# A change to a kernel

A Trainium2 kernel in raw Bass. Each change is traced through the code before it is run; then its result is given, and at the end why.

## The inputs

From the reference program:

~~~python
D_MODEL = 1024
BATCH = 1
SEQ = 256
DEPTH = 2
DEC_BATCH = 1
DEC_SEQ = 1024
PAST_LEN = 512
GRID_W = 64
DN_DK = 128
DN_DV = 128
DN_HEADS = (D_MODEL // 2) // DN_DV
DN_WIDTH = DN_HEADS * DN_DV
DN_CHUNK = 64
CONV_W = 3
SC_GROUPS = 4
SC_WIDTH = D_MODEL // 4
FO_GROUPS = 4
FO_GROUP_W = (D_MODEL // 4) // FO_GROUPS
FO_WIDTH = FO_GROUPS * FO_GROUP_W
D_MIX = DN_WIDTH + SC_WIDTH + FO_WIDTH
IN_SPLITS = (3 * DN_WIDTH, DN_WIDTH, DN_HEADS, DN_HEADS, DN_HEADS, DN_HEADS,
             SC_WIDTH, SC_WIDTH, SC_WIDTH, FO_WIDTH)
D_IN = sum(IN_SPLITS)
N_EXPERTS = 16
EC_CAPACITY = 2
D_EXPERT = 1024
N_MOD = 6
RMS_EPS = 1e-6
POS_BASE = 10000.0
kernel_name = 'hybrid_deltanet_conv_fourier_ec_diffusion_step'
_drawn_inputs = setup_inputs
def setup_inputs(seed: int = 0) -> dict:
    key = jax.random.key(seed)
    ks = jax.random.split(key, 24)
    f32 = jnp.float32
    nrm = lambda k, shape, s: jax.random.normal(k, shape, f32) * s
    dt = jnp.exp(jax.random.uniform(ks[11], (DEPTH, 2, DN_HEADS), f32,
                                    minval=math.log(1e-3), maxval=math.log(1e-1)))
    return {
        'x_prompt': nrm(ks[0], (BATCH, SEQ, D_MODEL), 1.0),
        'x_sample': nrm(ks[1], (DEC_BATCH, DEC_SEQ, D_MODEL), 1.0),
        'state_delta': nrm(ks[2], (DEC_BATCH, DEPTH, 2, DN_HEADS, DN_DK, DN_DV), DN_DK ** -0.5),
        'c': nrm(ks[3], (DEC_BATCH, D_MODEL), 1.0),
        'c_ctx': nrm(ks[4], (D_MODEL,), 1.0),
        'w_ada': nrm(ks[5], (DEPTH, D_MODEL, N_MOD * D_MODEL), 0.5 * D_MODEL ** -0.5),
        'b_ada': nrm(ks[6], (DEPTH, N_MOD * D_MODEL), 0.02),
        'norm1_w': 1.0 + nrm(ks[7], (DEPTH, D_MODEL), 0.02),
        'norm2_w': 1.0 + nrm(ks[8], (DEPTH, D_MODEL), 0.02),
        'w_in': nrm(ks[9], (DEPTH, D_MODEL, D_IN), D_MODEL ** -0.5),
        'dn_conv_w': nrm(ks[10], (DEPTH, CONV_W, 3 * DN_WIDTH), CONV_W ** -0.5),
        'dn_a_log': jnp.log(jax.random.uniform(ks[12], (DEPTH, 2, DN_HEADS), f32, minval=1.0, maxval=16.0)),
        'dn_dt_bias': jnp.log(jnp.expm1(dt)),
        'dn_norm_w': 1.0 + nrm(ks[13], (DEPTH, DN_DV), 0.02),
        'sc_conv_w': nrm(ks[14], (DEPTH, CONV_W, SC_WIDTH), CONV_W ** -0.5),
        'w_out': nrm(ks[15], (DEPTH, D_MIX, D_MODEL), D_MIX ** -0.5),
        'w_router': nrm(ks[16], (DEPTH, D_MODEL, N_EXPERTS), D_MODEL ** -0.5),
        'w_gate': nrm(ks[17], (DEPTH, N_EXPERTS, D_MODEL, D_EXPERT), D_MODEL ** -0.5),
        'w_up': nrm(ks[18], (DEPTH, N_EXPERTS, D_MODEL, D_EXPERT), D_MODEL ** -0.5),
        'w_down': nrm(ks[19], (DEPTH, N_EXPERTS, D_EXPERT, D_MODEL), D_EXPERT ** -0.5),
        'final_norm_w': 1.0 + nrm(ks[20], (D_MODEL,), 0.02),
    }
def setup_inputs(seed=0):
    import zlib
    import numpy as np
    out = dict(_drawn_inputs(seed))
    spreads = {}
    factors = {'state_delta': 5.7, 'norm2_w': 6.567, 'dn_norm_w': 8.0, 'final_norm_w': 2.945}
    for name, (base, spread) in spreads.items():
        noise = np.random.default_rng([zlib.crc32(name.encode()), seed]).standard_normal(out[name].shape)
        drawn = base * np.exp(spread * noise) if base else spread * noise
        out[name] = jnp.asarray(drawn.astype(out[name].dtype))
    for name, factor in factors.items():
        out[name] = (out[name] * factor).astype(out[name].dtype)
    return out
~~~

## The kernel

This version passes the check below. Parts that the changes do not touch are left out, as marked.

~~~python
from contextlib import ExitStack
import concourse.bass as bass
from concourse import mybir
F32 = mybir.dt.float32
BF16 = mybir.dt.bfloat16
U32 = mybir.dt.uint32
I32 = mybir.dt.int32
ALU = mybir.AluOpType
ACT = mybir.ActivationFunctionType
AX = mybir.AxisListType
ds = bass.ds
P = 128
D = 1024
# ... lines 14 to 24 left out
CAPL, CAPC = 2 * LAT // EXPERTS, 2 * CTX // EXPERTS
# ... lines 26 to 28 left out
BANK = 512
# ... lines 30 to 37 left out
def trunk(nc, x_prompt, x_sample, state_delta, c, c_ctx, w_ada, b_ada, norm1_w, norm2_w, w_in, dn_conv_w,
# ... lines 39 to 43 left out
    with ExitStack() as ctx:
# ... lines 45 to 52 left out
        area = sb("area", [P, 19200])
# ... lines 54 to 98 left out
        g1b = sb("g1b", [P, 2, D])
        crow = g1b[0:16, 0, 0:P]
        modrow = g1b[:].rearrange("p s d -> p (s d)")
        cum_rows = g1b[0:32 + T, 1, 0:P]
# ... lines 103 to 133 left out
        xf = [area[:, 1024 * t:1024 * t + 1024] for t in range(T)]
        x0 = [ring[:, at:at + 1024] for at in range(10240, 15360, 1024)]
        x0 += [area[:, at:at + 1024] for at in (2560, 3584, 4608, 8960, 9984)]
        x1 = [area[:, 1024 * t:1024 * t + 1024] for t in range(T)]
        xn1 = [area[:, at:at + 1024] for at in (10240, 11264)]
        squares1 = area[:, 12288:13312]
        xn0 = [area[:, at:at + 1024] for at in (*range(11008, 19200, 1024), 0, 1024)]
        wo = [area[:, at:at + 4096].rearrange("p (k c) -> p k c", k=KT) for at in (6144, 10240)]
        wo_end = ring[:, 9216:9728]
        LISTS, LHALF = 80, LAT // 2
        affs = area[:, 14336:14336 + 4 * LISTS].rearrange("p (j e) -> p j e", j=4)
        work = area[0:LISTS, 14848:14848 + LHALF]
        tv = area[0:LISTS, 15360:15360 + CAPL]
        ti = area[0:LISTS, 15488:15488 + CAPL].bitcast(U32)
        tf = area[0:LISTS, 15616:15616 + CAPL]
        tr = area[0:LISTS, 15744:15744 + CAPL]
        first_token = area[0:LISTS, 15872:15873]
        lists = area[:, 15904:15904 + 2 * LISTS].rearrange("p (i e) -> p i e", i=2)
        in_first = area[:, 16128:16128 + EXPERTS]
        merged = area[:, 16160:16160 + EXPERTS]
        square = area[:, 17664:18688]
        diag2 = [area[:, at:at + 1024].rearrange("p (k n) -> p k n", k=KT) for at in (6144, 7168)]
        xeL = [area[:, 1024 * i:1024 * i + 1024] for i in range(2)]
        QUARTERS, QW = P // CAPC, D // (P // CAPC)
        xeC = [area[:, 2048 + QW * i:2048 + QW * i + QW] for i in range(2)]
        xeT = [area[:, 4608 + 1280 * i:5888 + 1280 * i].rearrange("p (k n) -> p k n", k=KT) for i in range(2)]
        hid = area[:, 7168:8448].rearrange("p (k n) -> p k n", k=KT)
        yeL = [area[:, 8448 + 1024 * i:9472 + 1024 * i] for i in range(2)]
        yeC = [area[:, 10496 + QW * i:10496 + QW * i + QW] for i in range(2)]
        sg = area[:, 11008:11328].rearrange("p (b n) -> p b n", b=2)
        HK = KT // 2
        LOW, HIGH = slice(0, 64), slice(64, P)
        down = [ring[:, 4096 * i:4096 * i + 4096].rearrange("p (k f) -> p k f", k=KT) for i in (4, 5)]
        down11, down21 = down[0][:, 0:HK], down[0][:, HK:KT]
        down12, down22 = down[1][:, 0:HK], down[1][:, HK:KT]
        down_t1, down_t2, down_t4 = (x.rearrange("p (k f) -> p k f", k=HK) for x in (
            chain[:].rearrange("p a b n -> p (a b n)"), area[:, 2560:4608], area[:, 11328:13376]))
        down_t3 = down12
        hid_sums = LM[:].rearrange("p c n -> p (c n)")
        hid_s1, hid_s2, hid_s3, hid_s4 = (hid_sums[:, 256 * i:256 * i + 256].rearrange("p (k n) -> p k n", k=HK) for i in range(4))
# ... lines 174 to 180 stand in the diff
        GATE_ROWS = ps[:, 7 * BANK:8 * BANK]
        FILL = [ps[:, 3 * BANK:4 * BANK], ps[:, 7 * BANK:8 * BANK]]
        SETS = [(0, 4), (8, 10), (4, 8)]
        GRAM = [ps[:, 0:1024], ps[:, 2 * BANK:3 * BANK], ps[:, 4 * BANK:6 * BANK]]
        BACK = [ps[:, bank * BANK:(bank + 1) * BANK] for bank in (0, 2, 4)]
        PROD = [ps[:, bank * BANK:(bank + 1) * BANK] for bank in (1, 6, 5)]
        diag = [area[:, at:at + 1024].rearrange("p (k n) -> p k n", k=KT) for at in (4096, 5120)]
        bank6_low, bank6_high = ps[LOW, 6 * BANK:7 * BANK], ps[HIGH, 6 * BANK:7 * BANK]
        part6, part4 = ps[LOW, 7 * BANK:8 * BANK], ps[HIGH, 7 * BANK:8 * BANK]
        part2_low, part2_high = ps[LOW, 5 * BANK:5 * BANK + QW], ps[HIGH, 5 * BANK:5 * BANK + QW]
        part1, part5 = bank6_low, bank6_high
        part3, part7 = bank6_low, bank6_high
        def chunks(ap):
            return ap.rearrange("p (c n) -> p c n", n=P)
        def spread(col, n):
            return col.unsqueeze(len(col.shape)).to_broadcast(list(col.shape) + [n])
        def over(mat, n):
            return mat.unsqueeze(1).to_broadcast([P, n, P])
        local = []
        def lsem(name):
            s = sem(name)
            local.append(s)
            return s
        stored = lsem("stored")
        dve_step, pool_step = lsem("dve_step"), lsem("pool_step")
        shared = [lsem(f"phase_count{i}") for i in range(28)]
        (consts_in, pos_in, cond_ps, cond_ready, ada0_ps, row_pos_ps, pos_added, vectors_ps,
         vectors_ready, mod_rows_ready, mod_cols_ps) = shared[0:11]
        ada0_in, cond_zero = shared[11:15], shared[15]
        (gate_weights_in, xn_ready, x_squares, xnT_ps, hT_dve, hT_act, inv_ms, inv_rms, gate_rows_ps, gate_rows_sb) = (
            shared[16:24] + shared[26:28])
        row_pos_sb, mod_ready = lsem("row_pos_sb"), lsem("mod_ready")
        (states_in, o_ms, o_rms, o_normed, oT_ps, conv_done, kv_ps, qk_squares, square_sums_ps, key_scaled,
         vtok_ps, silu_done, key_square_ready, key_norm_ready, vtok_ready, state_ready, floor_ready, exponents_ready,
         betas_ready, key_scale_ready, decay_ready, gram_ps, decayed, u_ready, d_ready, qk_masked) = shared[0:26]
        (tables_in, w_out_in, branch_ps, channel_dft_ps, position_dft_ps, g1_ps, branch_act,
         channel_dft_sb, middle_tap, g1_ready, sine_ready, branch_dve, diag_ready, halves_folded) = shared[0:14]
        (mix_ps, x2T_ps, logits_ps, aff_rows_ps, lists_ps, mix_gated, x2_normed, aff_ready, h2_dve,
         h2_act, x2_squares, x2_inv_ms, x2_inv_rms, logits_exp, logits_max, mix_added, lists_ready,
         first_token_set, diag2_ready, g2_ps, logit_rows_ps, logit_rows_sb) = shared[0:20] + shared[22:24]
# ... lines 221 to 244 left out
        ring_landed = [sem(f"ring_landed{i}") for i in range(6)]
        ring_free = [sem(f"ring_free{i}") for i in range(6)]
        epoch = []
        for b in range(2):
            e = {n: sem(f"{n}{b}") for n in (
# ... lines 250 to 252 left out
                "ye_ps", "ye_sb",
# ... lines 254 to 258 left out
        sums = [dict(zip(("combined", "hid_summed", "part_sb", "lat_added"), shared[4 * b:4 * b + 4])) for b in range(2)]
# ... lines 260 to 338 left out
        def _(sp):
            def load_ring(slot, e):
# ... lines 341 to 343 left out
                sp.dma_start(ring[:, 4096 * slot:4096 * slot + 4096].rearrange("p (k f) -> p k f", k=KT),
                             src).then_inc(ring_landed[slot], 16)
# ... lines 346 to 498 left out
            sp.dma_start(g1b[:, 0, :], final_norm_w.rearrange("(a d) -> a d", a=1).to_broadcast([P, D])
# ... lines 500 to 507 left out
        def _(pe):
# ... lines 509 to 545 left out
            for l in range(DEPTH):
# ... lines 547 to 919 left out
                for j in range(QUARTERS):
                    last = mm(ps[CAPC * j:CAPC * j + CAPC, 4 * BANK:4 * BANK + QW], ones[:, 0:CAPC],
# ... lines 922 to 935 left out
                        last = transposes(ps[:, 2 * BANK + P * half:2 * BANK + P * half + P],
                                          xeC[b][:, P * half:P * half + P])
                    last.then_inc(E["xe_ps"], 1)
                def slot(i):
                    return ring[:, 4096 * i:4096 * i + 4096].rearrange("p (k f) -> p k f", k=KT)
                def arrived(i):
                    pe.wait_ge(ring_landed[i], 16)
                    pe.sem_clear(ring_landed[i])
                gather_T(0)
                with nc.Fori(0, EXPERTS // 2, engines=(mybir.EngineType.PE,), hint_back_edge=True) as i:
                    for b in range(2):
                        E = epoch[b]
                        pe.wait_ge(E["xe_sb"], 10)
                        for m in range(KT):
                            half = m // 4
                            if m % 4 == 0:
                                arrived(2 * half)
                                arrived(2 * half + 1)
                            if m >= 2:
                                pe.wait_ge(E["hid_sb"], m - 1)
                            for i in range(2):
                                at = (4 + m % 2) * BANK + CAP * i
                                for k in range(KT):
                                    last = mm(ps[:, at:at + CAP], slot(2 * half + i)[:, k, P * (m % 4):P * (m % 4) + P],
                                              xeT[b][:, k, :], start=(k == 0), stop=(k == KT - 1))
                            last.then_inc(E["gu_ps"], 1)
                            if m == 0:
                                pe.wait_ge(epoch[1 - b]["ye_sb"], 2)
                                if l + 1 < DEPTH:
                                    pe.wait_ge(epoch[1 - b]["ada_out"], 1)
                                pe.sem_inc(ep_arrive[1 - b], 1)
                        pe.wait_ge(ep_go[1 - b]["pe"], 1)
                        pe.sem_clear(ep_go[1 - b]["pe"])
                        gather_T(1 - b)
                        pe.wait_ge(E["hid_sb"], KT)
                        def products(*parts):
                            for k in range(HK):
                                for dst, left, right in parts:
                                    last = mm(dst, left[:, k], right[:, k], start=(k == 0), stop=(k == HK - 1))
                            last.then_inc(E["ye_ps"], 1)
# ... lines 976 to 981 stand in the diff
                        pe.wait_ge(sums[b]["hid_summed"], 2)
# ... lines 983 to 991 stand in the diff
                                at = QW * (j % 2)
                                tokens = hid_ctx[:, k - HK] if k >= HK and j >= 2 else hid[:, k, CAPL:CAP]
                                last = mm(ps[CAPC * j:CAPC * j + CAPC, 3 * BANK:3 * BANK + QW], tokens,
                                          down[j // 2][:, k, at:at + QW], start=(k == 0), stop=(k == KT - 1))
                        last.then_inc(E["ye_ps"], 1)
                        if l + 1 < DEPTH:
                            pe.wait_ge(E["ada_sum"], 2)
                            pe.wait_ge(epoch[1 - b]["xe_sb"], 10)
                            for i in range(2):
                                last = mm(ps[:, 2 * BANK + 256 + i:2 * BANK + 257 + i], ada_moe[2][:, 2 * b + i, :],
                                          ones[:, 0:1], start=True, stop=True)
                            last.then_inc(E["ada_ps"], 1)
                meet(pe, "pe")
        @block.scalar
        def _(act):
            f = nc.scalar.activation
            act.wait_ge(cond_ps, 1)
            act.wait_ge(cond_zero, 2)
            f(cond32[:, :, 0:2], ps[:, 0:16].rearrange("p (s k) -> p k s", s=2), ACT.Silu).then_inc(cond_ready, 1)
            for t in range(LT):
                act.wait_ge(row_pos_ps, t + 1)
                f(xn0[t][:, 0:512], ps[:, (5, 7)[t % 2] * BANK:(6, 8)[t % 2] * BANK], ACT.Copy).then_inc(row_pos_sb, 1)
            def mod_rows(j):
                act.wait_ge(ada0_ps, j + 1)
                f(modrow[:, 512 * j:512 * j + 512], ps[:, (1 + j) * BANK:(2 + j) * BANK], ACT.Copy).then_inc(mod_rows_ready, 1)
            def first_rms(t):
                if t < LT:
                    act.wait_ge(pos_added, 2 * (t + 1))
                else:
                    act.wait_ge(tile_in[t], 16)
                f(xn0[t], x0[t], ACT.Square, accum_out=small[:, t:t + 1]).then_inc(x_squares, 1)
                act.wait_ge(inv_ms, t + 1)
                f(small[:, 10 + t:11 + t], small[:, 10 + t:11 + t], ACT.Sqrt).then_inc(inv_rms, 1)
            mod_rows(0)
            mod_rows(1)
            first_rms(0)
            first_rms(1)
            mod_rows(2)
            first_rms(2)
            first_rms(3)
# ... lines 1032 to 1035 left out
            for l in range(DEPTH):
                for t in range(T + 1):
# ... lines 1038 to 1054 left out
                    if t - 1 in GATE_TILES[0:2] or t == T:
# ... lines 1056 to 1058 left out
                        f(gate_rows[:, a:b], GATE_ROWS[:, 0:b - a], ACT.Copy).then_inc(gate_rows_sb, 1)
# ... lines 1060 to 1070 left out
                with act.Fori(0, HEADS) as h:
# ... lines 1072 to 1080 left out
                    for j in range(3):
# ... lines 1082 to 1085 left out
                        else:
                            silu(j - 1)
                            if j == 2:
# ... lines 1089 to 1093 left out
                                f(square_rows, FILL[0][:, 0:3 * P], ACT.Copy).then_inc(square_rows_sb, 1)
# ... lines 1095 to 1102 left out
                        f(spare[j], PAB[1 - j % 2], ACT.Copy, scale=hcw[:, 3 + j:4 + j]).then_inc(conv0, 1)
                        if j == 1:
                            act.wait_ge(ada_rows_ps, 1)
                            f(ada_rows[:, 0], FILL[0], ACT.Copy).then_inc(ada_rows_sb, 1)
                    silu(2)
                    for g, (a, b) in enumerate(SETS):
                        act.wait_ge(mt_ps, g + 1)
                        f(LM[:, a:b], chunks(PROD[g])[:, 0:b - a], ACT.Copy).then_inc(lm_ready, 1)
                    act.wait_ge(key_norm_ready, 1)
                    for g, (a, b) in enumerate(SETS):
                        act.wait_ge(vtok_ps, g + 1)
                        for cc in range(a, b):
                            last = f(vtok[:, cc], chunks(BACK[g])[:, cc - a], ACT.Copy, scale=key_norm[:, cc:cc + 1])
# ... lines 1116 to 1119 left out
                    for i in range(6):
                        for g, (a, b) in enumerate(SETS):
                            act.wait_ge(prod_ps, 3 * i + g + 1)
                            f(PP[:, a:b], chunks(PROD[g])[:, 0:b - a], ACT.Copy).then_inc(prod_sb, 1)
                        for g, (a, b) in enumerate(SETS[0:3 if i < 5 else 0]):
                            act.wait_ge(back_ps, 3 * i + g + 1)
                            f(RS[:, a:b], chunks(BACK[g])[:, 0:b - a], ACT.Copy).then_inc(back_sb, 1)
                        if i == 0:
                            silu_z(0)
                        elif i < 4:
                            act.wait_ge(fill_ps, (2, 4, 5)[i - 1])
                            n = min(4, T - 4 * i + 4)
                            f(ktok[:, 4 * i - 4:4 * i - 4 + n], chunks(FILL[(i - 1) % 2])[:, 0:n], ACT.Copy).then_inc(fill_out, 1)
# ... lines 1133 to 1138 left out
                    f(ada_rows[:, 1], FILL[0], ACT.Copy).then_inc(ada_rows_sb, 1)
                    act.wait_ge(key_scaled, 2)
                    complete = []
                    for stp, live in SCAN:
                        for n, x, cc in live:
# ... lines 1144 to 1146 left out
                            f(chain[:, x, 3], XB(x)[:, 2 * P:3 * P], ACT.Copy, scale=hs[:, Q_KEND, x % 2, cc:cc + 1]
                              ).then_inc(vnew_sb, 1)
                            f(chain[:, x, 2], XB(x)[:, 2 * P:3 * P], ACT.Copy, scale=hs[:, Q_NB, x % 2, cc:cc + 1]
# ... lines 1150 to 1156 left out
                for t in range(2):
# ... lines 1158 to 1163 left out
                    f(spare[0], PAB[1], ACT.Copy).then_inc(branch_act, 1)
                    act.wait_ge(branch_dve, 2 * t + 1)
                    f(spare[2], spare[1], ACT.Copy, scale=cols[:, R_SCC + 2 + t:R_SCC + 3 + t]).then_inc(middle_tap, 1)
                    act.wait_ge(branch_ps, 4 * t + 3)
                    act.sem_inc(hw_free[1], 1)
                    f(spare[4 + t], PAB[0], ACT.Copy).then_inc(branch_act, 1)
                for n in range(4):
# ... lines 1171 to 1173 left out
                    if late:
                        f(YF(t)[0:1, HT, 0:P], dst[0:1, 512:512 + P], ACT.Copy)
                        f(YF(t)[:, LT:T], dst[:, 0:512].rearrange("p (c n) -> p c n", n=256), ACT.Copy
                          ).then_inc(channel_dft_sb, 1)
                    else:
                        f(YF(t)[:, 0:HT], dst.rearrange("p (c n) -> p c n", n=256), ACT.Copy).then_inc(channel_dft_sb, 1)
                for i in range(2):
                    act.wait_ge(g1_ps, i + 1)
                    f(g1b[:, i, :], ps[:, 6 * BANK:8 * BANK], ACT.Copy).then_inc(g1_ready, 1)
                for t in range(2):
                    act.wait_ge(position_dft_ps, 3 * t + 1)
                    f(sine_part(t), ps[:, (5, 1)[t] * BANK:(6, 2)[t] * BANK], ACT.Copy).then_inc(sine_ready, 1)
# ... lines 1186 to 1190 left out
                for i in range(T):
# ... lines 1192 to 1201 left out
                    f(small[:, 10 + i:11 + i], small[:, 10 + i:11 + i], ACT.Sqrt).then_inc(x2_inv_rms, 1)
                    if s:
                        act.wait_ge(x2_inv_rms, i + 1)
                        f(xn[i % 2], xt[i % 2], ACT.Copy, scale=small[:, 10 + i:11 + i]).then_inc(x2_normed, 1)
                    act.wait_ge(x2T_ps, i + 1)
                    if i >= 2:
                        act.wait_ge(logit_rows_ps, i - 1)
                    for k in range(KT if s else 4):
                        f(h2T[i % 2][:, k, :], ps[:, 4 * BANK + P * k:4 * BANK + P * k + P], ACT.Identity,
                          scale=A2[:, k, s:s + 1], bias=mod[:, SH2 + k, s:s + 1]).then_inc(h2_act, 1)
                    act.wait_ge(logit_rows_ps, i + 1)
                    if i >= 1:
                        act.wait_ge(logits_ps, i)
                    f(logit_rows, ps[:, 6 * BANK:6 * BANK + P], ACT.Copy).then_inc(logit_rows_sb, 1)
                softmax_exp(T - 1)
                act.wait_ge(g2_ps, 1)
                act.wait_ge(mix_gated, T)
                f(g1b[:, 0, :], ps[:, 2 * BANK:4 * BANK], ACT.Copy)
                f(g1b[:, 1, 0:QW], ps[:, 4 * BANK:4 * BANK + QW], ACT.Copy)
                meet(act, "act")
                def modulate(b):
                    E = epoch[b]
                    act.wait_ge(E["xe_ps"], 1)
                    for k in range(4):
                        f(xeT[b][:, k, 0:CAPL], ps[:, P * k:P * k + P], ACT.Identity, scale=A2[:, k, 0:1],
                          bias=mod[:, SH2 + k, 0:1]).then_inc(E["xe_sb"], 1)
                modulate(0)
                with act.Fori(0, EXPERTS // 2):
                    for b in range(2):
                        E = epoch[b]
                        for m in range(KT):
                            act.wait_ge(E["gu_ps"], m + 1)
                            if m % 4 == 3:
                                act.sem_inc(ring_free[m // 4 * 2], 1)
                                act.sem_inc(ring_free[m // 4 * 2 + 1], 1)
                            if m >= 2:
                                act.wait_ge(E["hid_sb"], m - 1)
                            f(sg[:, m % 2], ps[:, (4 + m % 2) * BANK:(4 + m % 2) * BANK + CAP], ACT.Silu
                              ).then_inc(E["gate_sb"], 1)
                        act.wait_ge(ep_go[1 - b]["act"], 1)
# ... lines 1242 to 1255 stand in the diff
                act.wait_ge(tile_in[t], 16)
                if t >= 1:
                    act.wait_ge(y_squares, t)
                f(area[:, 1024 * T:1024 * T + 1024], xf[t], ACT.Square, accum_out=small[:, t:t + 1]).then_inc(y_squares, 1)
                act.wait_ge(y_inv_ms, t + 1)
                f(small[:, 10 + t:11 + t], small[:, 10 + t:11 + t], ACT.Sqrt).then_inc(y_inv_rms, 1)
        @block.vector
        def _(dve):
            v = nc.vector
            step, gate_step = Steps(dve, dve_step), Steps(dve, gate_dve)
            v.memset(w48[:], 0.0).then_inc(cond_zero, 1)
            v.memset(cond32[:], 0.0).then_inc(cond_zero, 1)
            dve.wait_ge(consts_in, 48)
            dve.wait_ge(pos_in, 64)
            def add_pos(t):
                dve.wait_ge(tile_in[t], 16)
                dve.wait_ge(row_pos_sb, t + 1)
                v.tensor_tensor(x0[t][:, 0:512], x0[t][:, 0:512], xn0[t][:, 0:512], ALU.add).then_inc(pos_added, 1)
                v.tensor_tensor(x0[t][:, 512:1024], x0[t][:, 512:1024], col_pos, ALU.add).then_inc(pos_added, 1)
            def first_norm(t):
                dve.wait_ge(x_squares, t + 1)
                step(v.tensor_scalar(small[:, 10 + t:11 + t], small[:, t:t + 1], 1.0 / D, EPS, ALU.mult, ALU.add))
                v.reciprocal(small[:, 10 + t:11 + t], small[:, 10 + t:11 + t]).then_inc(inv_ms, 1)
                dve.wait_ge(inv_rms, t + 1)
                v.tensor_scalar(xn0[t], x0[t], small[:, 10 + t:11 + t], None, ALU.mult).then_inc(xn_ready, 1)
            add_pos(0)
            add_pos(1)
            first_norm(0)
            add_pos(2)
            first_norm(1)
            add_pos(3)
            first_norm(2)
            add_pos(4)
            first_norm(3)
            add_pos(5)
            first_norm(4)
            first_norm(5)
            dve.wait_ge(vectors_ps, 1)
            v.tensor_copy(allcols[:], ps[:, 5 * BANK:5 * BANK + 2 * P].rearrange("p (l n) -> p l n", l=2)[:, :, 0:ROWS]
                          ).then_inc(vectors_ready, 1)
# ... lines 1296 to 1299 left out
            for l in range(DEPTH):
# ... lines 1301 to 1339 left out
                gate_step(v.tensor_tensor(gate_neg, gate_gc, gate_neg, ALU.subtract))
# ... lines 1341 to 1349 left out
                with dve.Fori(0, HEADS) as h:
# ... lines 1351 to 1356 left out
                    for j in range(3):
                        if j == 1:
# ... lines 1359 to 1363 left out
                            v.tensor_tensor(hs[:, Q_END], gate_total, hs[:, Q_GC], ALU.subtract).then_inc(gate_sums, 1)
# ... lines 1365 to 1441 left out
                    for stp, live in SCAN:
                        for n, x, cc in live:
                            dve.wait_ge(ks_ps, n + 1)
                            v.scalar_tensor_tensor(out=chain[:, x, 1], in0=XA(x)[:, 0:P],
                                                   scalar=hs[:, Q_EG, x % 2, cc:cc + 1], in1=vtok[:, cc],
                                                   op0=ALU.mult, op1=ALU.subtract).then_inc(vprime, 1)
# ... lines 1448 to 1486 left out
                for t in range(2):
# ... lines 1488 to 1507 left out
                    v.tensor_tensor(folded(t, 1)[:, 1:half], u[:, 1:half], u[:, LAT - 1:half:-1], ALU.subtract
                                    ).then_inc(halves_folded, 1)
                for t in range(2):
# ... lines 1511 to 1515 left out
                    v.tensor_tensor(out[:, LAT // 2 + 1:LAT][:, ::-1], cosine[:, 1:], sine_part(t)[:, 1:], ALU.subtract)
# ... lines 1517 to 1528 left out
                def gate_mix(i):
# ... lines 1530 to 1534 left out
                    v.tensor_tensor(xn[b], ps[:, 2 * b * BANK:2 * b * BANK + D], g1b[:, int(i >= LT), :], ALU.mult
# ... lines 1536 to 1596 left out
                    v.tensor_scalar(tf[64:LISTS, CAPC * j:CAPC * j + CAPC], tf[64:LISTS, found], float(QUARTERS), float(j),
                                    ALU.mult, ALU.add)
                step(v.tensor_scalar(tf[64:LISTS, found], tf[64:LISTS, found], float(QUARTERS), float(QUARTERS - 1),
                                     ALU.mult, ALU.add))
                for src in (tv, tf):
                    step(v.tensor_copy(tr[32:48], src[32:48, ::-1]))
                    step(v.tensor_copy(src[32:48], tr[32:48]))
                v.memset(merged, 0.0).then_inc(lists_ready, 1)
                dve.wait_ge(lists_ps, 1)
                step(v.tensor_copy(lists, ps[:, 0:2 * LISTS].rearrange("p (i e) -> p i e", i=2)))
                val, idx = lists[:, 0], lists[:, 1]
                step(v.tensor_tensor(in_first, val[:, 0:EXPERTS], val[:, 32:32 + EXPERTS], ALU.is_ge))
                step(v.tensor_copy(merged, idx[:, 32:32 + EXPERTS]))
                step(v.copy_predicated(merged, in_first.bitcast(I32), idx[:, 0:EXPERTS]))
                for j in (0, EXPERTS):
                    w = EXPERTS if j == 0 else 1
                    v.tensor_tensor(tw[:, 0, j:j + w], val[:, 0:w], val[:, 32:32 + w], ALU.max)
                    v.tensor_copy(ix[:, 0, j:j + w], merged[:, 0:w])
                    v.tensor_copy(tw[:, 1, j:j + w], val[:, 64:64 + w])
                    v.tensor_copy(ix[:, 1, j:j + w], idx[:, 64:64 + w])
                meet(dve, "dve")
                def modulate(b):
                    E = epoch[b]
                    dve.wait_ge(E["xe_ps"], 1)
                    for k in range(4, 8):
                        v.tensor_scalar(xeT[b][:, k, 0:CAPL], ps[:, P * k:P * k + P], A2[:, k, 0:1],
                                        mod[:, SH2 + k, 0:1], ALU.mult, ALU.add).then_inc(E["xe_sb"], 1)
                    ctx_T = ps[:, 2 * BANK:2 * BANK + 2 * P].rearrange("p (h j n) -> p j h n", h=2, n=CAPC)
                    ctx_x = xeT[b][:, :, CAPL:CAP].rearrange("p (j h) n -> p j h n", h=2)
                    v.tensor_tensor(ctx_x, ctx_T, spread(A2[:, :, 1].rearrange("p (j h) -> p j h", h=2), CAPC), ALU.mult
                                    ).then_inc(E["moe_dve"], 1)
                    dve.wait_ge(E["moe_dve"], 1)
                    v.tensor_tensor(xeT[b][:, :, CAPL:CAP], xeT[b][:, :, CAPL:CAP],
                                    spread(mod[:, SH2:SH2 + KT, 1], CAPC), ALU.add).then_inc(E["xe_sb"], 2)
                modulate(0)
                with dve.Fori(0, EXPERTS // 2) as i:
                    for b in range(2):
                        E = epoch[b]
                        for m in range(KT):
                            dve.wait_ge(E["gate_sb"], m + 1)
# ... lines 1637 to 1649 stand in the diff
                        dve.sem_clear(ep_go[1 - b]["dve"])
# ... lines 1651 to 1672 stand in the diff
                        dve.wait_ge(E["ye_ps"], 5)
                        for half in range(2):
                            dve.sem_inc(ring_free[4 + half], 1)
                        v.scalar_tensor_tensor(out=yeC[b], in0=ps[:, 3 * BANK:3 * BANK + QW], scalar=cur[:, b, 1:2],
                                               in1=g1b[:, 1, 0:QW], op0=ALU.mult, op1=ALU.mult).then_inc(E["ye_sb"], 1)
                        if l + 1 < DEPTH:
                            dve.wait_ge(E["ada_ps"], 1)
                            v.tensor_tensor(mod[:, ds(i * 2 + b, 1), :].rearrange("p a s -> p (a s)"),
                                            ps[:, 2 * BANK + 256:2 * BANK + 258],
                                            allcols[:, ds(l + 1, 1), ds(i * 2 + b, 1)].rearrange("p a m -> p (a m)")
                                            .to_broadcast([P, 2]), ALU.add).then_inc(E["ada_out"], 1)
                        dve.drain().then_inc(ep_arrive[b], 1)
                meet(dve, "dve")
            step.reset()
            dve.wait_ge(norm_w_in, 16)
            for t in range(T):
                dve.wait_ge(y_squares, t + 1)
                step(v.tensor_scalar(small[:, 10 + t:11 + t], small[:, t:t + 1], 1.0 / D, EPS, ALU.mult, ALU.add))
                v.reciprocal(small[:, 10 + t:11 + t], small[:, 10 + t:11 + t]).then_inc(y_inv_ms, 1)
                dve.wait_ge(y_inv_rms, t + 1)
                v.scalar_tensor_tensor(out=xf[t], in0=xf[t], scalar=small[:, 10 + t:11 + t], in1=g1b[:, 0, :],
                                       op0=ALU.mult, op1=ALU.mult).then_inc(y_ready, 1)
        @block.gpsimd
        def _(pool):
            g = nc.gpsimd
            def ada_tile(buf, prod, sums, at, done, done0, chain_sem, n0):
                n = n0
                def then(ins):
                    nonlocal n
                    n += 1
                    ins.then_inc(chain_sem, 1)
                    pool.wait_ge(chain_sem, n)
                for s in range(2):
                    then(g.tensor_tensor(prod, buf, spread(cond32[:, :, s], P), ALU.mult))
                    then(g.tensor_tensor(prod[:, 0:4], prod[:, 0:4], prod[:, 4:8], ALU.add))
                    then(g.tensor_tensor(prod[:, 0:2], prod[:, 0:2], prod[:, 2:4], ALU.add))
                    g.tensor_tensor(sums[:, at + s, :], prod[:, 0], prod[:, 1], ALU.add).then_inc(done, 1)
                    pool.wait_ge(done, done0 + s + 1)
                return n
            for l in range(DEPTH):
                meet_pool(pool)
                with pool.Fori(0, HEADS):
# ... lines 1715 to 1723 left out
                    for d in range(2):
                        g.tensor_tensor(GB[:, d], GB[:, d], spread(hs[:, Q_GC, d], P), ALU.subtract).then_inc(exponents_ready, 1)
# ... lines 1726 to 1735 left out
                for t in range(T):
                    pool.wait_ge(mix_gated, t + 1)
                    pool.wait_ge(x2_in[t % 2], 16 * (t // 2 + 1))
                    g.tensor_tensor(xt[t % 2], xt[t % 2], xn[t % 2], ALU.add).then_inc(mix_added, 1)
                pool.wait_ge(mix_ps, T)
                for i in range(2):
                    g.tensor_tensor(diag2[i], over(ident, KT), spread(mod[:, G2:G2 + KT, i], P), ALU.mult
                                    ).then_inc(diag2_ready, 1)
                meet_pool(pool)
                def gather(b, e):
                    E = epoch[b]
                    g.tensor_copy(curi[:, b, :], ix[:, :, ds(e, 1)].rearrange("p s a -> p (s a)")).then_inc(pool_step, 1)
                    g.tensor_copy(cur[:, b, :], tw[:, :, ds(e, 1)].rearrange("p s a -> p (s a)")).then_inc(pool_step, 1)
                    pool.wait_ge(pool_step, 2)
                    pool.sem_clear(pool_step)
                    for s, (dst, rows_of) in enumerate(((xeL[b], xnorm), (xeC[b], xnorm_q))):
                        g.indirect_dma_start(out=dst, out_offset=None, in_=rows_of,
                                             in_offset=bass.IndirectOffsetOnAxis(ap=curi[:, b, s:s + 1], axis=0)
                                             ).then_inc(E[("gathered_lat", "gathered_ctx")[s]], 16)
                gather(0, 0)
                pool.sem_inc(epoch[1]["ye_sb"], 2)
                pool.sem_inc(epoch[1]["ada_out"], 1)
                pool.sem_inc(ep_arrive[1], 2)
                for s in ("gathered_lat", "gathered_ctx"):
                    pool.wait_ge(epoch[0][s], 16)
                with pool.Fori(0, EXPERTS // 2) as i:
                    for b in range(2):
                        E, O = epoch[b], epoch[1 - b]
                        pool.wait_ge(ep_arrive[1 - b], 3)
                        pool.sem_clear(ep_arrive[1 - b])
                        pool.dma_reset(nums([O["gathered_lat"], O["gathered_ctx"]]))
                        pool.sem_clear(nums(O.values()))
                        pool.sem_clear(nums(sums[1 - b].values()))
                        for x in ("pe", "act", "dve"):
                            pool.sem_inc(ep_go[1 - b][x], 1)
                        gather(1 - b, i * 2 + (b + 1))
                        if l + 1 < DEPTH:
                            pool.wait_ge(ada_landed, 16)
                            pool.sem_clear(ada_landed)
# ... lines 1775 to 1788 stand in the diff
                                ap=curi[:, b, s:s + 1], axis=0), in_=src, in_offset=None,
                                compute_op=ALU.add).then_inc(scattered[s], 16)
                        for s in scattered + [O["gathered_lat"], O["gathered_ctx"]]:
                            pool.wait_ge(s, 16)
                        pool.dma_reset(nums(scattered))
                        pool.sem_clear(nums(scattered))
                pool.wait_ge(ep_arrive[1], 2)
                pool.sem_clear(ep_arrive[1])
                pool.drain()
                pool.wait_ge(arrive, 4)
                pool.sem_clear(arrive)
                pool.sem_clear(nums(local))
                for E in epoch:
                    pool.dma_reset(nums([E["gathered_lat"], E["gathered_ctx"]]))
                    pool.sem_clear(nums(E.values()))
                for x in go.values():
                    pool.sem_inc(x, 1)
_INS = ["x_prompt", "x_sample", "state_delta", "c", "c_ctx", "w_ada", "b_ada", "norm1_w", "norm2_w", "w_in",
        "dn_conv_w", "dn_a_log", "dn_dt_bias", "dn_norm_w", "sc_conv_w", "w_out", "w_router", "w_gate", "w_up",
        "w_down", "final_norm_w"]
_OUTS = [(1, CTX, D), (1, LAT, D), (1, DEPTH, 2, HEADS, P, P)]
def _constants():
    import numpy as np
    i = np.arange(P)
    row, col = i[:, None], i[None, :]
    parts = [row == col, np.ones((P, P)), row <= col, row >= col, row > col, row < col]
    beside = (row // 2 == col // 2) & (row != col)
    parts += [beside & (col % 2 == 0), beside & (col % 2 == 1), beside & ((col % 4 == 0) | (col % 4 == 3))]
    parts += [(row // (2 * s) == col // (2 * s)) & (row // s != col // s) for s in LEVELS[1:]]
    ang = 2 * np.pi * np.outer(i % 64, i % 64) / 64
    same = row // 64 == col // 64
    parts += [np.cos(ang) * same, np.sin(ang) * same]
    parts += [np.full((P, 1), EPS), np.full((P, 1), -0.5 * np.log(P)), (-1.0) ** row / np.sqrt(LAT * 64)]
    parts += [np.zeros((P, 16)), np.ones((P, 16)), np.zeros((P, 16))]
    parts += [row % 32 == np.arange(EXPERTS)[None, :]]
    consts = np.concatenate([p.astype(np.float32) for p in parts], axis=1)
    def dft(n):
        ang = 2 * np.pi * (np.outer(np.arange(n), np.arange(n)) % n) / n
        return (np.stack([np.cos(ang), -np.sin(ang)]) / np.sqrt(n * 64)).astype(np.float32)
# ... lines 1828 to 1853 left out
~~~

## The check

Each version is built for the chip and then run in the instruction-level simulator with its race detector on. The run must end, and the outputs must be finite and agree with the reference within bounds. A version can fail by a data race, a semaphore race, a deadlock, NaN or inf, wrong values, a read of memory that it has not written, or a refusal by the build. The simulator fills memory that was never written with NaN and refuses most reads of bytes that still belong to an earlier tile. The race detector takes semaphore waits and drains, with what follows from them, as order. Queue order serves between TensorE's matmuls and transposes, except in the row-tile case below; on another engine it does not order a compute instruction's write after an earlier compute instruction's read, whatever the distance. It also counts as data races, when nothing orders them, two engines on one PSUM bank and 32-partition quadrant, reads included; two matmuls from different row tiles of one tiling mode into one bank and quadrant; and two Pool instructions in which different Q7 cores both read or both write the same 16 partitions, the cores being counted from each operand's start partition. A wait on an engine's compute instruction covers its earlier compute instructions. Most reads of SBUF or PSUM bytes last written under another tensor's name are refused, padding included.

## Change 1, to the kernel above

~~~diff
--- before.py
+++ after.py
@@ -174,7 +174,7 @@
         hid_ctx = hid_sums[:, 1024:1024 + HK * CAPC].rearrange("p (k n) -> p k n", k=HK)
         hid11, hid12 = hid[:, 0:HK, LOW], hid[:, HK:KT, LOW]
         hid21, hid22 = hid[:, 0:HK, HIGH], hid[:, HK:KT, HIGH]
-        moved = area[LOW, 18496:18496 + BANK]
+        moved, moved2 = area[LOW, 18496:18496 + BANK], g1b[LOW, 1, QW:2 * QW]
         ps = ctx.enter_context(nc.psum_tensor("ps", [P, 8 * BANK], F32))
         PAB = [ps[:, 0:N], ps[:, 4 * BANK:4 * BANK + N]]
         GATE_TILES = [b // P for a, b in SPANS]
@@ -976,6 +976,7 @@
                         pe.wait_ge(sums[b]["combined"], 1)
                         arrived(4)
                         arrived(5)
+                        products((part2_low, hid12, down21[:, :, 0:QW]), (part2_high, hid12, down21[:, :, QW:BANK]))
                         pe.wait_ge(sums[b]["hid_summed"], 1)
                         products((part1, hid11, down11), (part5, hid_s1, down_t1))
                         pe.wait_ge(sums[b]["combined"], 3)
@@ -983,9 +984,8 @@
                         products((part6, hid_s2, down_t2), (part4, hid22, down_t4))
                         pe.wait_ge(sums[b]["combined"], 4)
                         pe.wait_ge(sums[b]["hid_summed"], 4)
-                        pe.wait_ge(sums[b]["part_sb"], 3)
+                        pe.wait_ge(sums[b]["part_sb"], 4)
                         products((part3, hid_s4, down22), (part7, hid_s3, down_t3))
-                        products((part2_low, hid12, down21[:, :, 0:QW]), (part2_high, hid12, down21[:, :, QW:BANK]))
                         pe.wait_ge(sums[b]["hid_summed"], 5)
                         for k in range(KT):
                             for j in range(QUARTERS):
@@ -1242,14 +1242,13 @@
                         act.sem_clear(ep_go[1 - b]["act"])
                         modulate(1 - b)
                         act.wait_ge(E["ye_ps"], 1)
+                        f(moved2, part2_high, ACT.Copy).then_inc(sums[b]["part_sb"], 1)
+                        act.wait_ge(E["ye_ps"], 2)
                         f(yeL[b][LOW, 0:BANK], part1, ACT.Copy).then_inc(sums[b]["part_sb"], 1)
                         f(yeL[b][HIGH, BANK:D], part5, ACT.Copy).then_inc(sums[b]["part_sb"], 1)
                         f(moved, part5, ACT.Copy).then_inc(sums[b]["part_sb"], 1)
                         act.wait_ge(sums[b]["lat_added"], 1)
                         f(yeL[b][HIGH, 0:BANK], yeL[b][LOW, BANK:D], ACT.Copy).then_inc(sums[b]["part_sb"], 1)
-                        act.wait_ge(E["ye_ps"], 4)
-                        act.wait_ge(sums[b]["lat_added"], 2)
-                        f(moved[:, 0:QW], part2_high, ACT.Copy).then_inc(sums[b]["part_sb"], 1)
                         act.drain().then_inc(ep_arrive[b], 1)
                 meet(act, "act")
             for t in range(T):
@@ -1637,13 +1636,23 @@
                             at = (4 + m % 2) * BANK + CAP
                             v.tensor_tensor(hid[:, m, :], ps[:, at:at + CAP], sg[:, m % 2], ALU.mult
                                             ).then_inc(E["hid_sb"], 1)
+                            if m == 5:
+                                dve.wait_ge(ring_landed[4], 16)
+                                dve.wait_ge(ring_landed[5], 16)
+                                v.tensor_tensor(down_t1, down12, down11, ALU.subtract).then_inc(sums[b]["combined"], 1)
+                            if m == 6:
+                                dve.wait_ge(sums[b]["combined"], 1)
+                                v.tensor_tensor(down_t2, down22, down_t1, ALU.subtract).then_inc(sums[b]["combined"], 1)
                         dve.wait_ge(E["hid_sb"], KT)
                         v.tensor_tensor(hid_s1, hid21, hid22, ALU.add).then_inc(sums[b]["hid_summed"], 1)
                         dve.wait_ge(sums[b]["hid_summed"], 1)
                         v.tensor_tensor(hid_s2, hid_s1, hid11, ALU.subtract).then_inc(sums[b]["hid_summed"], 1)
+                        dve.wait_ge(sums[b]["combined"], 2)
+                        v.tensor_tensor(down_t4, down21, down_t2, ALU.subtract).then_inc(sums[b]["combined"], 1)
                         dve.wait_ge(sums[b]["hid_summed"], 2)
                         v.tensor_tensor(hid_s4, hid12, hid_s2, ALU.subtract).then_inc(sums[b]["hid_summed"], 1)
                         v.tensor_tensor(hid_s3, hid21, hid11, ALU.subtract).then_inc(sums[b]["hid_summed"], 1)
+                        v.tensor_tensor(down_t3, down12, down22, ALU.subtract).then_inc(sums[b]["combined"], 1)
                         v.tensor_tensor(hid_ctx, hid[:, 0:HK, CAPL:CAP], hid[:, HK:KT, CAPL:CAP], ALU.add
                                         ).then_inc(sums[b]["hid_summed"], 1)
                         dve.wait_ge(ep_go[1 - b]["dve"], 1)
@@ -1651,22 +1660,20 @@
                         modulate(1 - b)
                         low1, low2, high1, high2 = yeL[b][LOW, 0:BANK], yeL[b][LOW, BANK:D], yeL[b][HIGH, 0:BANK], yeL[b][HIGH, BANK:D]
                         added, part_sb = sums[b]["lat_added"], sums[b]["part_sb"]
-                        dve.wait_ge(E["ye_ps"], 2)
-                        dve.wait_ge(part_sb, 1)
+                        dve.wait_ge(E["ye_ps"], 3)
+                        dve.wait_ge(part_sb, 2)
                         v.tensor_tensor(low2, part6, low1, ALU.add).then_inc(added, 1)
-                        dve.wait_ge(part_sb, 4)
+                        v.tensor_tensor(low1[:, 0:QW], part2_low, low1[:, 0:QW], ALU.add).then_inc(added, 1)
+                        v.tensor_tensor(low1[:, QW:BANK], low1[:, QW:BANK], moved2, ALU.add).then_inc(added, 1)
+                        dve.wait_ge(part_sb, 5)
                         v.tensor_tensor(low2, low2, moved, ALU.add).then_inc(added, 1)
-                        dve.wait_ge(E["ye_ps"], 3)
-                        dve.wait_ge(added, 2)
+                        dve.wait_ge(E["ye_ps"], 4)
+                        dve.wait_ge(added, 4)
                         v.tensor_tensor(low2, part3, low2, ALU.add).then_inc(added, 1)
                         v.tensor_tensor(high1, part7, high1, ALU.add).then_inc(added, 1)
-                        dve.wait_ge(added, 4)
+                        dve.wait_ge(added, 6)
                         v.tensor_tensor(high2, high2, high1, ALU.add).then_inc(added, 1)
                         v.tensor_tensor(high1, part4, high1, ALU.add).then_inc(added, 1)
-                        dve.wait_ge(E["ye_ps"], 4)
-                        v.tensor_tensor(low1[:, 0:QW], part2_low, low1[:, 0:QW], ALU.add).then_inc(added, 1)
-                        dve.wait_ge(part_sb, 5)
-                        v.tensor_tensor(low1[:, QW:BANK], low1[:, QW:BANK], moved[:, 0:QW], ALU.add).then_inc(added, 1)
                         dve.wait_ge(added, 8)
                         v.scalar_tensor_tensor(out=yeL[b], in0=yeL[b], scalar=cur[:, b, 0:1],
                                                in1=g1b[:, 0, :], op0=ALU.mult, op1=ALU.mult).then_inc(E["ye_sb"], 1)
@@ -1775,14 +1782,6 @@
                             ada_tile(ada_moe[0][0], ada_moe[1], ada_moe[2], 2 * b, E["ada_sum"], 0, pool_step, 0)
                             pool.sem_clear(pool_step)
                             pool.sem_inc(ada_free, 1)
-                        pool.wait_ge(ring_landed[4], 16)
-                        pool.wait_ge(ring_landed[5], 16)
-                        g.tensor_tensor(down_t1, down12, down11, ALU.subtract).then_inc(sums[b]["combined"], 1)
-                        pool.wait_ge(sums[b]["combined"], 1)
-                        g.tensor_tensor(down_t2, down22, down_t1, ALU.subtract).then_inc(sums[b]["combined"], 1)
-                        pool.wait_ge(sums[b]["combined"], 2)
-                        g.tensor_tensor(down_t4, down21, down_t2, ALU.subtract).then_inc(sums[b]["combined"], 1)
-                        g.tensor_tensor(down_t3, down12, down22, ALU.subtract).then_inc(sums[b]["combined"], 1)
                         for s, (src, rows_of) in enumerate(((yeL[b], xres), (yeC[b], xres_q))):
                             pool.wait_ge(E["ye_sb"], s + 1)
                             g.indirect_dma_start(out=rows_of, out_offset=bass.IndirectOffsetOnAxis(
~~~

### Trace

**Step 1. Hunks in order.**
- H1: `moved2 = g1b[LOW, 1, QW:2 * QW]`, new scratch, 64 partitions.
- H2: PE issues the part2 products (bank 5, hid12, down21) first, before `hid_summed` 1.
- H3: the PE wait before part3/part7 becomes `part_sb` 4, and the late part2 products go.
- H4: ACT copies part2_high to moved2 first, after `ye_ps` 1. part1/part5 follow `ye_ps` 2, and the late copy goes.
- H5: DVE forms down_t1 at m == 5, down_t2 at m == 6, then down_t4 and down_t3 among the hid sums. `combined` is now incremented by DVE.
- H6: DVE combination order and the counts of `ye_ps`, `part_sb` and `lat_added` change.
- H7: Pool loses its ring waits and the four subtractions.

**Step 2. Sizes.** CAPL = 2*1024/16 = 128 and CAPC = 2*256/16 = 32, so CAP = 160, QUARTERS = 4 and QW = 256. moved2 covers columns 256:512 of row 1 of g1b. part2_high is 64 by 256, so the shapes match. The printed MoE code reads `g1b[:, 0, :]` and `g1b[:, 1, 0:QW]`, both disjoint from moved2. Mixer uses of g1b end before `meet`. The omitted lines could hold another view of these columns. ACT writes moved2 before DVE reads it, under the name g1b.

**Step 3. Can PE clear ring_landed under the DVE wait?** DVE waits for `ring_landed[4]` and `[5]`, then issues down_t1 with `combined` +1. PE runs `pe.wait_ge(sums[b]["combined"], 1)` before `arrived(4)`, so both DVE waits are past before either clear. On the next trip, could DVE meet the stale 16? It has passed `ye_ps` 5, issued after the clears, so no.

**Step 4. Does moving the wait into the m loop close a cycle?** At m = 5, DVE has already incremented hid_sb to 6, and PE at m = 7 needs only 6. The ring load needs `ring_free[4 + half]`, which DVE gave in the previous expert. SP's load order is left out; with slots 0 to 5 in expert order nothing waits on this DVE point. No printed wait makes a cycle.

**Step 5. Overwrites of the down sums.** down_t1 (chain), down_t2 (area 2560:4608) and down_t4 (area 11328:13376) were read by PE in the previous expert. DVE waited for that expert's `ye_ps` 5, which covers PE's earlier matmuls. xeC ends at 2560, xeT starts at 4608 and sg ends at 11328, so nothing printed overlaps. The placement of ada_moe is left out. The first trip stands behind `meet`.

**Step 6. Order within the DVE sums.** down_t2 reads down_t1 after `combined` 1. down_t4 reads down_t2 after `combined` 2. down_t3 overwrites down12, which down_t1 read; the wait for `combined` 1 orders that. PE's part2 operand is down21, which nobody overwrites. PE needs `combined` 4 before down_t3, and the context product comes later still. Increments run t1, t2, t4, t3, so 3 means down_t4, as before. Start partitions are all 0, so the Vector hang condition in the Trainium skill's VectorE page is not met. The `ring_free` increment follows `ye_ps` 5, which itself follows `combined` 4, so SP cannot reload under a DVE access.

**Step 7. Clears of sums.** Could Pool's clear of `sums[b]` wipe the early increment at m = 5? Pool clears it in the preceding half-trip, before `pool.sem_inc(ep_go[1 - b][x], 1)`. DVE waits for that signal in the preceding half-trip. For b = 0 on trip 0 the clear belongs to the phase boundary; for b = 1 DVE took ep_go[1] in the first half. The clear comes first every time.

**Step 8. Bank 5.** m = 7 used bank 5 for gate and up. PE waits for `hid_sb` 8 before part2, and that DVE multiply waited for `gate_sb` 8, so both readers are done. The low product writes quadrants 0 and 1, the high one 2 and 3, so the `first_mm` zero regions described on the Trainium skill's PSUM page are disjoint. ACT reads 64:128 while DVE reads 0:64: separate quadrants. The next bank 5 write, at m = 1 of the next expert, follows `ye_sb` 2, after every part2 reader. Contraction spans 128 rows, so no row tiles differ.

**Step 9. Counts.** ye_ps: part2 1, part1/5 2, part6/4 3, part3/7 4, context 5. part_sb: moved2 1, low1 2, high2 3, moved 4, high1 5. DVE needs low1 and part6: waits 3 and 2 give them. PE overwrites bank 6 only after 4, which covers the three ACT reads of part1 and part5. DVE's wait for 5 covers moved and ACT's read of low2.

lat_added: low2 1, low1 left 2, low1 right 3, low2+moved 4, low2+part3 5, high1 6, high2 7, high1+part4 8. The waits 4, 6 and 8 protect low2, high1 and the final multiply. ACT's wait for 1 still means low2 is written. The part_sb 5 it yields also orders the DVE read of low2. PE never waits on lat_added.

**Step 10. Is low1 written too early?** `v.tensor_tensor(low2, part6, low1, ALU.add)` reads low1. The next DVE line writes `low1[:, 0:QW]` with no wait, and the third writes the other half. The check's text says queue order does not order a DVE write after an earlier read, so this is a real suspicion.

The two writers are in-place: each also reads exactly the bytes it writes. The passing version has an exact instance under the same detector: `high2 = high2 + high1` followed at once by `high1 = part4 + high1`, both signalling only afterwards, with no wait between. That version passes, which is evidence that the detector accepts a write whose own instruction rereads the bytes. It is evidence and not a stated rule, so doubt remains. In value, each op's stream follows the former, so low2 gets part6 + part1 as intended.

**Step 11. Reuse of moved2 and arithmetic.** ACT rewrites moved2 in the next expert after its `ye_ps` 1. PE issues that only after `ye_sb` 2 of this expert, hence after DVE's read. low1 ends as part1 + part2 in both halves; low2, high1 and high2 receive the same terms as before. The Pool block takes no needed wait with it: its scatter still waits for `ye_sb`.

**Step 12. Weighing.** No deadlock, count error or value change was found. The riskiest access is the in-place update of low1 right after its read; the high1 pair in the passing version has the same form and is accepted. For moved2, `dve.wait_ge(part_sb, 2)` closes the read and the PE wait for `ye_sb` closes the rewrite. The forecast is a pass, with a data race over low1 as the main alternative.

Verdict before the run: it passes the check (chance of passing: 77 in 100).

### Result

The version failed with a data race.

~~~text
RaceCondition: Single-core race (core 0)
WRITE(area) without proper synchronization with prior op READ(area) which is DVE instruction #982, but this WRITE is only synchronized with DVE instructions through #980.
Prior Instruction I-7418 : DVE TensorTensor wait:S[phase_count2]>=2 out=[dt.float32@area_set+8960:[[19200, 64], [1, 512]]] in=[dt.float32@ps_set+3584:[[4096, 64], [1, 512]], dt.float32@area_set+8448:[[19200, 64], [1, 512]]] op=AluOpType.add  update:S[phase_count3]++1
Current Instruction I-7419 : DVE TensorTensor out=[dt.float32@area_set+8448:[[19200, 64], [1, 256]]] in=[dt.float32@ps_set+2560:[[4096, 64], [1, 256]], dt.float32@area_set+8448:[[19200, 64], [1, 256]]] op=AluOpType.add  update:S[phase_count3]++1
~~~

## Trying a fix

Step 10 raised this hazard. I-7418 is the `part6` add, reading `low1` at area 8448 as DVE #982; I-7419 overwrites `low1[:, 0:QW]`, covered only through #980. H6 made them adjacent. A wait for `added` 1 must separate them; the `high2`/`high1` pair needs `added` 7.

~~~diff
--- before.py
+++ after.py
@@ -1664,4 +1664,5 @@
                         dve.wait_ge(part_sb, 2)
                         v.tensor_tensor(low2, part6, low1, ALU.add).then_inc(added, 1)
+                        dve.wait_ge(added, 1)
                         v.tensor_tensor(low1[:, 0:QW], part2_low, low1[:, 0:QW], ALU.add).then_inc(added, 1)
                         v.tensor_tensor(low1[:, QW:BANK], low1[:, QW:BANK], moved2, ALU.add).then_inc(added, 1)
@@ -1674,4 +1675,5 @@
                         dve.wait_ge(added, 6)
                         v.tensor_tensor(high2, high2, high1, ALU.add).then_inc(added, 1)
+                        dve.wait_ge(added, 7)
                         v.tensor_tensor(high1, part4, high1, ALU.add).then_inc(added, 1)
                         dve.wait_ge(added, 8)
~~~

The wait for 1 completes the read of `low1` before either half is rewritten. The wait for 7 does the same for `high1`, whose pair the detector had accepted. Both counts come from DVE instructions already issued, so neither wait can deadlock, and the totals stay at 8. The remaining risk is a fault hidden behind this stop: left-out users of the scratch or of `g1b`, or the moved subtractions. The printed orders of those hold. Chance of passing: 86 in 100.

The patched version passed the check.

The pass confirms that the wait for `added` 1 cures the reported race, though the patched version was not run on a chip. The cause says that the `high2`/`high1` pair "needs `added` 7", but the starting kernel passes with no wait there. By the check's wording the second wait supplies missing order, yet no run tested it alone. The change otherwise stays whole.

## Why change 1 failed

The check's text decides the case: outside TensorE, queue order does not order a compute instruction's write after an earlier compute instruction's read. Before the change, `dve.wait_ge(added, 4)` lay between the low2 sum and the low1 sums and required the first low2 increment.

Whether a chip would be harmed is unclear. The Trainium skill's VectorE page measures stale read-after-write with no semaphore and says that an op which is not held starts earlier. No run shown measures this write after a read on a chip.

The trace in hindsight. Step 10 stood at the right pair and quoted the rule, then set it aside. It assumed that a write is accepted when its own instruction rereads the bytes. Step 12 repeated this by saying that the `high1` pair has the same form, and rested its forecast on it. No printed rule says so, and the refused write does reread them. The support was the pair `v.tensor_tensor(high2, high2, high1, ALU.add)` and `v.tensor_tensor(high1, part4, high1, ALU.add)`, called an exact instance.

It is not exact: there both accesses to high1 cover the same 512 columns, while here a 512-wide read meets a 256-wide write. That pair passed in the starting kernel with no printed wait between its lines; the patched version puts `dve.wait_ge(added, 7)` there. What made the detector accept it before is not shown, and the difference in width is only a possible reason.

The printed code was enough to ask for a wait: the first one on `added` after the low2 sum is `dve.wait_ge(added, 4)`, behind both writes to low1. Step 9's counts hold, but its waits come after the hazard.

To carry over. When a change puts a write behind an instruction of the same engine, other than TensorE, that reads the same bytes, look for a wait or drain before the write that covers the read. A wait on the reader's increment serves, and so does one on a later compute instruction of that engine. That the write's own instruction rereads the bytes does not supply the order. A neighbouring pair that passes without one does not replace that wait.
